# A change to a kernel

A Trainium2 kernel in raw Bass. Each change is traced through the code before it is run; then its result is given, and at the end why.

## The inputs

From the reference program:

~~~python
D_MODEL = 2048
BATCH = 1
SEQ = 256
DEPTH = 1
HEAD_DIM = 128
MOBA_HEADS = 8
MOBA_WIDTH = MOBA_HEADS * HEAD_DIM
MOBA_BLOCK = 256
MOBA_TOPK = 3
MOBA_Q_CHUNK = 16
DN_HEADS = 8
DN_WIDTH = DN_HEADS * HEAD_DIM
DN_CONV = 4
DN_CHUNK = 64
NORM_EPS = 1e-6
IN_SPLITS = (MOBA_WIDTH, MOBA_WIDTH, MOBA_WIDTH, MOBA_WIDTH,
             3 * DN_WIDTH, DN_WIDTH,
             DN_HEADS, DN_HEADS,
             D_MODEL, D_MODEL)
IN_WIDTH = sum(IN_SPLITS)
kernel_name = "moba_gated_deltanet_hybrid"
_drawn_inputs = setup_inputs
def setup_inputs(seed: int = 0) -> dict:
    key = jax.random.key(seed)
    ks = jax.random.split(key, 12)
    f32 = jnp.float32
    nrm = lambda k, shape, scale: jax.random.normal(k, shape, f32) * scale
    x = jax.random.normal(ks[0], (BATCH, SEQ, D_MODEL), f32)
    norm_gain = 1.0 + nrm(ks[1], (DEPTH, D_MODEL), 0.02)
    w_in = nrm(ks[2], (DEPTH, D_MODEL, IN_WIDTH), D_MODEL ** -0.5)
    conv_w = nrm(ks[3], (DEPTH, DN_CONV, 3 * DN_WIDTH), DN_CONV ** -0.5)
    a_log = jnp.log(jax.random.uniform(ks[4], (DEPTH, DN_HEADS), f32, 1.0, 16.0))
    dt = jnp.exp(jax.random.uniform(ks[5], (DEPTH, DN_HEADS), f32, math.log(1e-3), math.log(1e-1)))
    dt_bias = dt + jnp.log(-jnp.expm1(-dt))
    dn_norm_gain = 1.0 + nrm(ks[6], (DEPTH, HEAD_DIM), 0.02)
    w_branch_a = nrm(ks[7], (DEPTH, MOBA_WIDTH, D_MODEL), MOBA_WIDTH ** -0.5)
    w_branch_b = nrm(ks[8], (DEPTH, DN_WIDTH, D_MODEL), DN_WIDTH ** -0.5)
    w_out = nrm(ks[9], (DEPTH, D_MODEL, D_MODEL), D_MODEL ** -0.5)
    final_norm_gain = 1.0 + nrm(ks[10], (D_MODEL,), 0.02)
    return {"x": x, "norm_gain": norm_gain, "w_in": w_in, "conv_w": conv_w,
            "a_log": a_log, "dt_bias": dt_bias, "dn_norm_gain": dn_norm_gain,
            "w_branch_a": w_branch_a, "w_branch_b": w_branch_b, "w_out": w_out,
            "final_norm_gain": final_norm_gain}
def setup_inputs(seed=0):
    import zlib
    import numpy as np
    out = dict(_drawn_inputs(seed))
    spreads = {}
    factors = {'norm_gain': 4.98, 'dn_norm_gain': 8.0, 'final_norm_gain': 2.866}
    for name, (base, spread) in spreads.items():
        noise = np.random.default_rng([zlib.crc32(name.encode()), seed]).standard_normal(out[name].shape)
        drawn = base * np.exp(spread * noise) if base else spread * noise
        out[name] = __import__('jax').numpy.asarray(drawn.astype(out[name].dtype))
    for name, factor in factors.items():
        out[name] = (out[name] * factor).astype(out[name].dtype)
    return out
~~~

## The kernel

This version passes the check below. Parts that the changes do not touch are left out, as marked.

~~~python
from contextlib import ExitStack
import concourse.bass as bass
from concourse import mybir
ALU = mybir.AluOpType
ACT = mybir.ActivationFunctionType
AX_X = mybir.AxisListType.X
F32 = mybir.dt.float32
F32R = mybir.dt.float32r
P = 128
SEQ, D = 256, 2048
T = SEQ // P
KT = D // P
H = 8
W = H * P
CH = 512
OFF_A = 0
OFF_B = 4 * W
OFF_BETA = 8 * W
OFF_GATE = OFF_BETA + 2 * H
NG = 2 * D // CH
NC = D // CH
RING = 4
UK = 2
UNITS = 3 * KT // UK
SLOTS = 3 * KT
LEAD = 3
BU = H // UK
OU = KT // UK
FIRST_A = H * UNITS
FIRST_B = FIRST_A + NC * BU
FIRST_O = FIRST_B + NC * BU
LEVELS = 6
EPS = 1e-6
SCALE = float(P) ** -0.5
FAR = -1e30
C_CONV, C_G, C_CUM, C_BETA, C_REST, C_SLOPE, C_ALL = 0, 12, 14, 16, 18, 19, 20
XU = KT // UK
S_TURN, S_DEC, S_KK = 18, 20, 24
S_Y = [31, 35, 39, 43, 47, 51]
S_XY = [y + 1 for y in S_Y]
S_XT = [y - 1 for y in S_Y]
# ... lines 42 to 44 left out
M_TURN, M_QK, M_EXP, M_PT, M_PV, M_YT = 34, 37, 40, 42, 44, 47
def build(nc, x, norm_gain, w_in, conv_w, a_log, dt_bias, dn_norm_gain, w_a, w_b, w_out,
          final_gain, out):
    ctx = ExitStack()
    with ctx:
        def sb(name, shape, dt=F32):
            return ctx.enter_context(nc.sbuf_tensor(name, shape, dt))
        def sem(name):
            return ctx.enter_context(nc.semaphore(name))
# ... lines 54 to 56 left out
        xt_hi = sb("xt_hi", [P, KT, SEQ], F32R)
        xt_lo = sb("xt_lo", [P, KT, SEQ], F32R)
# ... lines 59 to 64 left out
        x_sb = gate[:, 0:NC, :, :].rearrange("p c t n -> p (c t n)").rearrange("p (t d) -> p t d", t=T)
        last = gate[:, NC + NC // 2, :, :]
        cols = sb("cols", [P, P])
        dn_gain = sb("dn_gain", [P, P])
        alog = sb("alog", [P, H])
        dtb = sb("dtb", [P, H])
        ident = sb("ident", [P, P])
# ... lines 72 to 85 left out
        half = sb("half", [P, 4])
# ... lines 87 to 89 left out
        sp = sb("sp", [P, 4, T, H])
# ... lines 91 to 98 left out
        rows = convs[:, 0:P]
# ... lines 100 to 130 left out
        pj = [ctx.enter_context(nc.psum_tensor(f"pj{i}", [P, T, CH], F32)) for i in range(2)]
        dn_ps = ctx.enter_context(nc.psum_tensor("dn_ps", [P, 2 * CH], F32))
        mo_ps = ctx.enter_context(nc.psum_tensor("mo_ps", [P, 2 * CH], F32))
        A, B = dn_ps[:, 0:CH], dn_ps[:, CH:2 * CH]
        C, E = mo_ps[:, 0:CH], mo_ps[:, CH:2 * CH]
# ... lines 136 to 138 left out
        x_landed = [sem(f"x_landed{i}") for i in range(XU)]
        first_landed, first_hi, first_lo = sem("first_landed"), sem("first_hi"), sem("first_lo")
        rows_landed, small_landed, wba_landed = sem("rows_landed"), sem("small_landed"), sem("wba_landed")
        const_made, ident_made, const_step = sem("const_made"), sem("ident_made"), sem("const_step")
        cols_turned, cols_ready = sem("cols_turned"), sem("cols_ready")
        x_turned, xt_hi_ready, xt_lo_ready = sem("x_turned"), sem("xt_hi_ready"), sem("xt_lo_ready")
        x_squared, x_squared_act, rx_mean, rx_ready = (sem(n) for n in (
# ... lines 146 to 186 left out
        def wait_chunk(eng, t, chunk, last_unit):
            if t == 0:
                eng.wait_ge(tile0_done, chunk + 1)
            else:
                eng.wait_ge(unit_used, last_unit + 1)
        def parts(number):
            spare = number - (FIRST_O + NC * OU - RING)
            if spare < 0:
                return w_hi[:, number % RING, :], w_lo[:, number % RING, :]
            cs = slice(spare % 2 * UK * CH, (spare % 2 + 1) * UK * CH)
            return tuple(m[:, :, :].rearrange("p h t -> p (h t)")[:, cs]
                         for m in ((ya_hi, ya_lo), (yb_hi, yb_lo))[spare // 2])
        @block.sync
        def _(sp):
            sp.dma_start(rows[0:96, :], conv_w.rearrange("j (b c) -> (j b) c", c=P)).then_inc(rows_landed, 16)
            sp.dma_start(rows[96:96 + KT, :], norm_gain.rearrange("(k c) -> k c", c=P)).then_inc(rows_landed, 16)
            def iteration(h, first):
                head_col = h * P if first else sp.snap(h * P)
                gate_col = OFF_GATE if first else sp.snap(h * CH + OFF_GATE)
                for j in range(UNITS):
                    slot = j % RING
                    if first:
                        for g in range(max(2 * j - 1, 0), min(2 * j + 1, XU)):
                            cs = slice(g * UK * P, (g + 1) * UK * P)
                            sp.dma_start(x_sb[:, :, cs], x[:, cs].rearrange("(t p) n -> p t n", p=P)
                                         ).then_inc(x_landed[g], 16)
                    used = None if first and j < RING else h * UNITS + j - RING + 1
                    k = (j % (KT // UK)) * UK
                    if used is not None:
                        sp.wait_ge(lo_ready, used)
                    for i in range(UK) if first and j == 0 else reversed(range(UK)):
                        r = slice((k + i) * P, (k + i + 1) * P)
                        dst = w_raw[:, slot, i * CH:(i + 1) * CH]
                        if j < UNITS // 3 * 2:
                            branch = 1 if j < UNITS // 3 else 0
                            dst = dst.rearrange("p (a n) -> p a n", a=4)
                            src = w_in[r, branch * 4 * W:(branch + 1) * 4 * W].rearrange(
                                "p (a w) -> p a w", a=4)[:, :, bass.ds(head_col, P)]
                        else:
                            src = w_in[r, bass.ds(gate_col, CH)]
                        landed = first_landed if first and j == 0 and i == 0 else w_landed[slot]
                        sp.dma_start(dst, src).then_inc(landed, 16)
                    if first and j == RING - 1:
                        sp.dma_start(wba[:, :].rearrange("p (k n) -> p k n", k=KT),
                                     w_in[:, OFF_BETA:OFF_GATE].rearrange("(k p) n -> p k n", p=P)
                                     ).then_inc(wba_landed, 16)
                        sp.dma_start(dn_gain[:, :], dn_norm_gain.rearrange("(a n) -> a n", a=1).to_broadcast([P, P])
                                     ).then_inc(small_landed, 16)
                        sp.dma_start(alog[:, :], a_log.rearrange("(a n) -> a n", a=1).to_broadcast([P, H])
                                     ).then_inc(small_landed, 16)
                        sp.dma_start(dtb[:, :], dt_bias.rearrange("(a n) -> a n", a=1).to_broadcast([P, H])
                                     ).then_inc(small_landed, 16)
            iteration(0, True)
            with sp.Fori(1, H) as h:
                iteration(h, False)
            def chunk(wmat, c, units, first_unit):
                col = c * CH if isinstance(c, int) else sp.snap(c * CH)
                for j in range(units):
                    slot = j % RING
                    sp.wait_ge(lo_ready, c * units + (first_unit + j - RING + 1))
                    for i in reversed(range(UK)):
                        k = UK * j + i
                        sp.dma_start(w_raw[:, slot, i * CH:(i + 1) * CH],
                                     wmat[k * P:(k + 1) * P, bass.ds(col, CH)]).then_inc(w_landed[slot], 16)
# ... lines 251 to 274 left out
        def _(pool):
# ... lines 276 to 306 left out
            pool.affine_select(out=far[:, P:3 * P], in_=sm[:, P:3 * P], compare_op=ALU.is_ge, fill=FAR, base=P,
                               pattern=[[-1, 2 * P]], channel_multiplier=1).then_inc(const_step, 1)
            done = 16
            for n in range(LEVELS):
                s = 2 << n
                blocks = own[:, n, :].rearrange("p (b c) -> p b c", c=s)
                pool.affine_select(out=blocks, in_=ones[:, :].rearrange("p (b c) -> p b c", c=s), compare_op=ALU.is_ge,
# ... lines 314 to 319 left out
            pool.wait_ge(const_step, done)
            pool.tensor_tensor(neg1[:, :], ident[:, :], own[:, 0, :], ALU.subtract).then_inc(const_step, 1)
            for n in range(LEVELS):
                wider = own[:, n + 1, :] if n + 1 < LEVELS else ones[:, :]
# ... lines 324 to 336 left out
            pool.wait_ge(const_step, done)
            pool.memset(half[:, 0:2], -0.5).then_inc(const_made, 1)
            def inv_sqrt(dst, src, n):
                return pool.tensor_tensor(dst, src, half[:, 0:n], ALU.pow)
            def output_norm(h):
                pool.wait_ge(o_mean, h + 1)
                inv_sqrt(ro[:, 1, :], ro[:, 0, :], T).then_inc(ro_ready, 1)
            def head(h, first):
                if not first:
                    output_norm(h - 1)
                if not first:
                    pool.wait_ge(conv_step, 12 * h)
                    pool.wait_ge(sm_ready, h)
                    pool.wait_ge(dsub_ready, 5 * h)
                    pool.wait_ge(weight_ready, h)
                row = tabs[:, bass.ds(h, 1), :]
                pool.tensor_copy(hs[:, 0:C_G], row[:, :, 0:C_G].rearrange("p a c -> p (a c)")).then_inc(taps_ready, 1)
                if first:
                    pool.wait_ge(tabs_ready, 9)
                pool.tensor_copy(hs[:, C_G:C_ALL], row[:, :, C_G:C_ALL].rearrange("p a c -> p (a c)")).then_inc(hs_ready, 1)
                pool.wait_ge(dn_z_ready, h + 1)
                pool.tensor_tensor(dn_z[:, :, :], dn_z[:, :, :],
                                   dn_gain[:, None, :].to_broadcast([P, T, P]), ALU.mult).then_inc(dn_zg_ready, 1)
                pool.wait_ge(norm_eps, h + 1)
                if not first:
                    pool.wait_ge(vb_ready, T * h)
                pool.tensor_tensor(kn[:, 3, :], kn[:, 0, :], half[:, 2:4], ALU.pow).then_inc(norm_ready, 1)
                pool.wait_ge(w_ready, h + 1)
                for n in range(LEVELS):
                    pool.tensor_tensor(mt[:, n, :], w[:, :], levels[:, n, :], ALU.mult).then_inc(mt_ready, 1)
                    pool.wait_ge(v_ready, (LEVELS + 1) * h + n + 1)
                    pool.tensor_tensor(xo[:, :], v[:, :], own[:, n, :], ALU.mult).then_inc(xo_ready, 1)
                pool.wait_ge(v_ready, (LEVELS + 1) * (h + 1))
                if not first:
                    pool.wait_ge(y1_done, h)
                for t, part in ((0, causal), (1, lower)):
                    pool.tensor_tensor(xf[:, t, :], v[:, :], part[:, :], ALU.mult).then_inc(xf_ready, 1)
            pool.wait_ge(rx_mean, 1)
            inv_sqrt(rx[:, 4:6], rx[:, 2:4], T).then_inc(rx_ready, 1)
            pool.wait_ge(tabs_pool, H)
            pool.wait_ge(tabs_ready, 3)
            pool.wait_ge(small_landed, 48)
            head(0, True)
            with pool.Fori(1, H) as h:
                head(h, False)
# ... lines 382 to 393 left out
        def _(pe):
            def keep_busy(n):
                for _ in range(n):
                    pe.transpose(pj[1][:, 1, 0:P], ident[:, :], ident[:, :])
            pe.wait_ge(ident_made, 1)
            keep_busy(10)
            pe.wait_ge(rows_landed, 32)
            pe.transpose(E[:, 0:96 + KT], rows[0:96 + KT, :], ident[0:96 + KT, 0:96 + KT]).then_inc(cols_turned, 1)
            banks = [A, B, C, E]
            def turn_x(g):
                pe.wait_ge(x_landed[g], 16)
                if g == 3:
                    pe.wait_ge(cols_ready, 1)
                if g >= 4:
                    pe.wait_ge(xt_lo_ready, 2 * (g - 3))
                for q in range(4):
                    k, t = 2 * g + q // 2, q % 2
                    mm = pe.transpose(banks[g % 4][:, q * P:(q + 1) * P], x_sb[:, t, k * P:(k + 1) * P], ident[:, :])
                mm.then_inc(x_turned, 1)
            def unit(slot, number, hi, lo, k0, bank, kt_all, free, between=None):
                pe.wait_ge(lo_ready, number + 1)
                for t in range(T):
                    if k0 == 0:
                        free(t)
                    for i in range(UK):
                        k = k0 + i
                        tok = slice(t * P, (t + 1) * P)
                        cs = slice(i * CH, (i + 1) * CH)
                        pe.matmul(bank[:, t, :], hi[:, k, tok], w_hi[:, slot, cs], start=(k == 0), stop=False)
                        pe.matmul(bank[:, t, :], hi[:, k, tok], w_lo[:, slot, cs], start=False, stop=False)
                        mm = pe.matmul(bank[:, t, :], lo[:, k, tok], w_hi[:, slot, cs], start=False,
                                       stop=(k == kt_all - 1))
                    if t == T - 1:
                        mm.then_inc(unit_used, 1)
                    elif k == kt_all - 1:
                        mm.then_inc(tile0_done, 1)
                    if between is not None:
                        between(t)
            def first_unit():
                keep_busy(4)
                turn_x(0)
                keep_busy(10)
                turn_x(1)
                keep_busy(6)
                for k in range(UK):
                    if k == 0:
                        pe.wait_ge(first_lo, 1)
                    else:
                        pe.wait_ge(lo_ready, 1)
                    pe.wait_ge(xt_lo_ready, k + 1)
                    for t in range(T):
                        tok = slice(t * P, (t + 1) * P)
                        cs = slice(k * CH, (k + 1) * CH)
                        pe.matmul(pj[0][:, t, :], xt_hi[:, k, tok], w_hi[:, 0, cs], start=(k == 0), stop=False)
                        pe.matmul(pj[0][:, t, :], xt_hi[:, k, tok], w_lo[:, 0, cs], start=False, stop=False)
                        mm = pe.matmul(pj[0][:, t, :], xt_lo[:, k, tok], w_hi[:, 0, cs], start=False, stop=False)
                mm.then_inc(unit_used, 1)
                turn_x(2)
                turn_x(3)
            def dn_step(s, h, first=False):
                if s == S_TURN:
                    pe.wait_ge(dn_nat_ready, T * h + T)
                    if not first:
                        pe.wait_ge(yb_lo_ready, h)
                    for p in range(3):
                        for t in range(T):
                            mm = pe.transpose(dn_ps[:, (p * T + t) * P:(p * T + t + 1) * P],
                                              dn_nat[:, t, p * P:(p + 1) * P], ident[:, :])
                    mm.then_inc(dn_turned, 1)
                if s == S_DEC:
                    pe.wait_ge(hs_ready, h + 1)
                    if not first:
                        pe.wait_ge(ya_ready, T * h)
                    for t in range(T):
                        mm = pe.matmul(E[:, t * P:(t + 1) * P], hs[:, C_G + t:C_G + t + 1].to_broadcast([P, P]),
                                       causal[:, :], start=True, stop=True)
                    mm.then_inc(dec_done, 1)
                if s == S_KK:
                    pe.wait_ge(convs_ready, 3 * (h + 1))
# ... lines 473 to 479 left out
                    for t in range(T):
                        mm = pe.transpose(E[:, t * P:(t + 1) * P], convs[:, t * P:(t + 1) * P], ident[:, :])
                    mm.then_inc(nat_done, 1)
                if s in S_XT:
                    pe.wait_ge(v_ready, (LEVELS + 1) * h + S_XT.index(s) + 1)
# ... lines 485 to 514 left out
            def mo_step(s, h, first=False):
                if s == M_TURN:
                    pe.wait_ge(mo_nat_ready, T * h + T)
                    pe.wait_ge(vb_ready, T * h + T)
                    for p in range(2):
                        for t in range(T):
                            mm = pe.transpose(C[:, (p * T + t) * P:(p * T + t + 1) * P],
                                              mo_nat[:, t, p * P:(p + 1) * P], ident[:, :])
                    mm.then_inc(mo_turned, 1)
                if s == M_QK:
                    pe.wait_ge(moT_ready, h + 1)
# ... lines 526 to 528 left out
                if s == M_PT:
                    pe.wait_ge(prob_ready, T * h + T)
                    for i in range(3):
                        mm = pe.transpose(C[:, i * P:(i + 1) * P], prob[:, i * P:(i + 1) * P], ident[:, :])
                    mm.then_inc(pt_done, 1)
                if s == M_PV:
                    pe.wait_ge(pt_ready, h + 1)
# ... lines 536 to 539 left out
                if s == M_YT:
                    pe.wait_ge(ya_ready, T * h + T)
                    for t in range(T):
                        mm = pe.transpose(C[:, t * P:(t + 1) * P], ya[:, t, :], ident[:, :])
                    mm.then_inc(yaT_done, 1)
            def beta_decay_inputs():
                pe.wait_ge(const_made, 1)
                pe.wait_ge(wba_hi_ready, 1)
                pe.wait_ge(wba_lo_ready, 2)
                n = 2 * H
                for k in range(KT):
                    pe.matmul(E[0:2 * n, 0:SEQ], wba_parts[:, k, :, :].rearrange("p e n -> p (e n)"), xt_hi[:, k, :],
                              start=(k == 0), stop=False)
                    mm = pe.matmul(E[0:n, 0:SEQ], wba_parts[:, k, 0, :], xt_lo[:, k, :], start=False, stop=(k == KT - 1))
                mm.then_inc(ba_done, 1)
            def beta_decay_turned():
                pe.wait_ge(baT_ready, 1)
                n = 2 * H
                for t in range(T):
                    mm = pe.matmul(C[:, t * n:(t + 1) * n], baT[:, t * P:(t + 1) * P], fold[:, :], start=True, stop=True)
                mm.then_inc(ba_turned, 1)
            def cumulate():
                pe.wait_ge(g_ready, 1)
                pe.wait_ge(beta_ready, 2)
                g = gl[:, :, :].rearrange("p t h -> p (t h)")
                pe.matmul(C[:, 64:64 + T * H], causal[:, :], g, start=True, stop=True)
                pe.matmul(C[:, 128:128 + T * H], ones[:, :], g, start=True, stop=True)
                pe.matmul(C[:, 192:192 + H], causal_flip[:, :], gl[:, 1, :], start=True, stop=True)
                pe.matmul(C[:, 256:256 + H], flip[:, :], beta[:, 1, :], start=True, stop=True).then_inc(cum_done, 1)
            def iteration(h, first):
                for j in range(1 if first else 0, UNITS):
                    c = j // (KT // UK)
                    k0 = (j % (KT // UK)) * UK
                    def free(t, c=c):
                        if c == 0:
                            if not first:
                                pe.wait_ge(gate_ready, T * h - T + t + 1)
                        if c == 1 and not first:
                            pe.wait_ge(mo_nat_ready, T * h - T + t + 1)
                        if c == 2:
                            pe.wait_ge(dn_nat_ready, T * h + t + 1)
                    if first and j < XU:
                        pe.wait_ge(xt_lo_ready, UK * j + UK)
                    def between(t, j=j):
                        s = T * j + t
                        if not first:
                            dn_step(s + SLOTS, h - 1)
                        dn_step(s, h, first)
                        mo_step(s, h, first)
                        if first and s == 2 * XU - 2:
                            beta_decay_turned()
                        if first and s == 2 * XU + 1:
                            cumulate()
                    unit(j % RING, h * UNITS + j, xt_hi, xt_lo, k0, pj[c % 2], KT, free, between)
                    if first and j + 3 < XU:
                        turn_x(j + 3)
                    if first and j == XU - 2:
                        beta_decay_inputs()
            first_unit()
# ... lines 599 to 603 left out
                    def free(t):
                        if number == 0:
                            pe.wait_ge(gate_ready, T * (H - 1) + t + 1)
                        elif number == 1:
                            pe.wait_ge(mo_nat_ready, T * H)
                        else:
                            pe.wait_ge(a_gated, T * (number - 2) + t + 1)
                    def between(t, j=j):
                        dn_step(dn + T * j + t + SLOTS, H - 1)
# ... lines 613 to 617 left out
            def turn_merged(c):
                pe.wait_ge(merged, T * c + T)
                ps = [dn_ps, mo_ps][c % 2]
                if c >= 2:
                    pe.wait_ge(mT_lo_ready, 2 * (c - 1))
                for half in range(2):
                    for q in range(4):
                        i, t = 2 * half + q // 2, q % 2
                        mm = pe.transpose(ps[:, (4 * half + q) * P:(4 * half + q + 1) * P],
                                          gate[:, NC + c, t, i * P:(i + 1) * P], ident[:, :])
                    mm.then_inc(mT_done, 1)
            for c in range(NC):
                def free(t, c=c):
                    if c < 2:
                        pe.wait_ge(a_gated, T * (c + 2) + t + 1)
                    else:
                        pe.wait_ge(b_gated, T * (c - 2) + t + 1)
# ... lines 635 to 641 left out
                def free(t, c=c):
                    if c < 2:
                        pe.wait_ge(b_gated, T * (c + 2) + t + 1)
                    else:
                        pe.wait_ge(sum_ready, T * (c - 2) + t + 1)
# ... lines 647 to 654 left out
            for t in range(T):
                pe.wait_ge(sum_ready, T * (c - 2) + t + 1)
                tok = slice(t * P, (t + 1) * P)
                for k in range(KT):
# ... lines 659 to 666 left out
                    if t == T - 1 and k % UK == UK - 1:
                        mm.then_inc(unit_used, 1)
                    elif k == KT - 1:
                        mm.then_inc(tile0_done, 1)
        @block.scalar
        def _(act):
            def split(slot, number, landed, first=False):
                act.wait_ge(w_landed[slot], landed - 16 if slot == 0 else landed)
                if not first:
                    act.wait_ge(unit_used, number - RING + 1)
                act.activation(w_hi[:, slot, :], w_raw[:, slot, :], ACT.Copy).then_inc(hi_ready, 1)
            act.wait_ge(ident_made, 1)
            act.activation(fr[:, 0, 0:1], ident[:, 0:1], ACT.Copy).then_inc(table_loaded, 1)
            act.wait_ge(cols_ready, 1)
            x_banks = [A, B, C, E]
            for g in range(XU):
                act.wait_ge(x_turned, g + 1)
                for k in (2 * g, 2 * g + 1):
                    act.activation(xt_hi[:, k, :], x_banks[g % 4][:, (k % 2) * SEQ:(k % 2 + 1) * SEQ], ACT.Copy,
                                   scale=cols[:, 96 + k:97 + k]).then_inc(xt_hi_ready, 1)
                    if k == 0:
                        act.wait_ge(first_landed, 16)
                        act.activation(w_hi[:, 0, 0:CH], w_raw[:, 0, 0:CH], ACT.Copy).then_inc(first_hi, 1)
                    if k == 1:
                        act.wait_ge(w_landed[0], 16)
                        act.activation(w_hi[:, 0, CH:], w_raw[:, 0, CH:], ACT.Copy).then_inc(hi_ready, 1)
                if g > 0:
                    split(g % RING, g, (g // RING + 1) * 32, g < RING)
            def start_stats():
                act.wait_ge(wba_landed, 16)
                act.activation(wba_parts[:, :, 0, :], wba[:, :].rearrange("p (k n) -> p k n", k=KT),
                               ACT.Copy).then_inc(wba_hi_ready, 1)
                act.activation(gate[:, NC:NC + NC // 2, :, :].rearrange("p c t n -> p (c t n)"), x_sb[:, 0, :], ACT.Square,
                               accum_out=rx[:, 0:1]).then_inc(x_squared_act, 1)
            def tables():
                act.wait_ge(ba_done, 1)
                act.activation(baT[:, :], E[0:4 * H, 0:SEQ], ACT.Copy).then_inc(baT_ready, 1)
                act.wait_ge(rx_ready, 1)
                act.wait_ge(ba_turned, 1)
                for t in range(T):
                    act.activation(ba[:, t, :], C[:, t * 2 * H:(t + 1) * 2 * H], ACT.Copy,
                                   scale=rx[:, 4 + t:5 + t]).then_inc(ba_ready, 1)
                act.wait_ge(ba_ready, T)
                act.activation(ba[:, :, 0:H], ba[:, :, 0:H], ACT.Exp, scale=-1.0).then_inc(beta_exp, 1)
                act.wait_ge(tab_step, 2)
                act.activation(sp[:, 1, :, :], sp[:, 1, :, :], ACT.Exp).then_inc(tab_act, 1)
                act.wait_ge(small_landed, 48)
                act.activation(alog[:, :], alog[:, :], ACT.Exp).then_inc(tab_act, 1)
                act.wait_ge(tab_act, 2)
                act.activation(sp[:, 2, :, :], sp[:, 1, :, :], ACT.Ln, bias=ones[:, 0:1]).then_inc(tab_act, 1)
            def dn_step(s, h, first=False):
# ... lines 718 to 730 left out
                if s == S_KK - 1:
# ... lines 732 to 735 left out
                    act.activation(convs[:, 2 * P:].rearrange("p (a n) -> p a n", n=P)[:, 0:4:3, :],
                                   conv[:, 1:3, SEQ - 1:P - 1:-1], ACT.Silu).then_inc(convs_ready, 1)
                    act.activation(convs[:, 3 * P:5 * P].rearrange("p (a n) -> p a n", n=P),
                                   conv[:, 1:3, 0:P], ACT.Silu).then_inc(convs_ready, 1)
# ... lines 740 to 808 left out
            def gates(h, t):
                wait_chunk(act, t, 3 * h + 2, UNITS * h + UNITS - 1)
                act.activation(gate[:, bass.ds(h, 1), t, :].rearrange("p a n -> p (a n)"), pj[0][:, t, :],
                               ACT.Copy, scale=rx[:, 4 + t:5 + t]).then_inc(gate_ready, 1)
            def iteration(h, first):
                for s in range(SLOTS):
                    if first and s == 2 * XU - 6:
                        start_stats()
                    if first and s == 2 * XU - 1:
                        tables()
                    if not first:
                        dn_step(s + SLOTS, h - 1)
                    dn_step(s, h, first)
                    mo_step(s, h, first)
                    if s == SLOTS - 2:
                        gates(h, 0)
                    if s == SLOTS - 1:
                        gates(h, 1)
                    n = s // 2 + LEAD
                    if s % 2 == (1 if s >= SLOTS - 2 else 0) and not (first and n < XU):
                        split(n % RING, h * UNITS + n, (h * (UNITS // RING) + n // RING + 1) * 32)
# ... lines 830 to 832 left out
            def tail_split(n):
                if n < FIRST_O + NC * OU - RING:
                    split(n % RING, n, (n // RING + 1) * 32)
                else:
                    slot = n % RING
                    act.wait_ge(w_landed[slot], (n // RING + 1) * 32 - (16 if slot == 0 else 0))
                    act.activation(parts(n)[0], w_raw[:, slot, :], ACT.Copy).then_inc(hi_ready, 1)
# ... lines 840 to 849 left out
            def merged_hi(c):
                ps = [dn_ps, mo_ps][c % 2]
                for half in range(2):
                    act.wait_ge(mT_done, 2 * c + half + 1)
                    act.activation(xt_hi[:, 4 * c + 2 * half:4 * c + 2 * half + 2, :].rearrange("p k t -> p (k t)"),
                                   ps[:, half * CH:(half + 1) * CH], ACT.Copy).then_inc(mT_hi_ready, 1)
# ... lines 856 to 859 left out
            def squares(c):
                for t in range(T):
                    act.wait_ge(sum_ready, T * c + t + 1)
                    if T * c + t >= 2:
                        act.wait_ge(f_squared, T * c + t - 1)
                    act.activation(sq[:, t, :], gate[:, c, t, :], ACT.Square,
                                   accum_out=fs[:, t, c:c + 1]).then_inc(f_squared, 1)
# ... lines 867 to 874 left out
            act.wait_ge(fr_ready, T)
            act.activation(gate[:, 0, 1, :], gate[:, 0, 1, :], ACT.Copy, scale=fr[:, 2, 1:2]).then_inc(y_act, 1)
        @block.vector
        def _(dve):
            def split(slot, number, first=False):
                dve.wait_ge(hi_ready, number + 1)
                dve.tensor_tensor(w_lo[:, slot, :], w_raw[:, slot, :], w_hi[:, slot, :].bitcast(F32),
                                  ALU.subtract).then_inc(lo_ready, 1)
            dve.wait_ge(cols_turned, 1)
            dve.tensor_copy(cols[:, 0:96 + KT], E[:, 0:96 + KT]).then_inc(cols_ready, 1)
            dve.wait_ge(cols_ready, 1)
            x_banks = [A, B, C, E]
            for g in range(XU):
                dve.wait_ge(xt_hi_ready, 2 * g + 2)
                for k in (2 * g, 2 * g + 1):
                    src = x_banks[g % 4][:, (k % 2) * SEQ:(k % 2 + 1) * SEQ]
                    dve.scalar_tensor_tensor(out=xt_lo[:, k, :], in0=src, scalar=cols[:, 96 + k:97 + k],
                                             in1=xt_hi[:, k, :].bitcast(F32), op0=ALU.mult,
                                             op1=ALU.subtract).then_inc(xt_lo_ready, 1)
                    if k < UK:
                        dve.wait_ge(*((first_hi, 1) if k == 0 else (hi_ready, 1)))
                        cs = slice(k * CH, (k + 1) * CH)
                        dve.tensor_tensor(w_lo[:, 0, cs], w_raw[:, 0, cs], w_hi[:, 0, cs].bitcast(F32),
                                          ALU.subtract).then_inc(first_lo if k == 0 else lo_ready, 1)
                if g > 0:
                    split(g % RING, g)
            def start_stats():
                dve.wait_ge(const_made, 1)
                taps = cols[:, 0:96].rearrange("p (j a h) -> p h a j", j=4, a=3)
                for a in range(3):
                    dve.tensor_copy(tabs[:, :, C_CONV + 4 * a:C_CONV + 4 * a + 4], taps[:, :, a, :]).then_inc(tabs_ready, 1)
                dve.wait_ge(wba_hi_ready, 1)
                dve.tensor_tensor(wba_parts[:, :, 1, :], wba[:, :].rearrange("p (k n) -> p k n", k=KT),
                                  wba_parts[:, :, 0, :].bitcast(F32), ALU.subtract).then_inc(wba_lo_ready, 1)
                n = 2 * H
                dve.tensor_tensor(fold[:, :], ident[0:2 * n, 0:n], ident[0:2 * n, n:2 * n], ALU.add).then_inc(wba_lo_ready, 1)
                dve.tensor_tensor_reduce(gate[:, NC + NC // 2:2 * NC, :, :].rearrange("p c t n -> p (c t n)"),
                                         x_sb[:, 1, :], x_sb[:, 1, :], 1.0, 0.0, ALU.mult,
                                         ALU.add, rx[:, 1:2]).then_inc(x_squared, 1)
                dve.wait_ge(x_squared, 1)
                dve.wait_ge(x_squared_act, 1)
                dve.tensor_scalar(rx[:, 2:4], rx[:, 0:2], 1.0 / D, EPS, ALU.mult, ALU.add).then_inc(rx_mean, 1)
            def tables():
                dve.wait_ge(ba_ready, T)
                dve.wait_ge(small_landed, 48)
                dve.tensor_tensor(sp[:, 0, :, :], ba[:, :, H:2 * H], dtb[:, None, :].to_broadcast([P, T, H]),
                                  ALU.add).then_inc(tab_step, 1)
                dve.wait_ge(tab_step, 1)
                dve.scalar_tensor_tensor(out=sp[:, 1, :, :], in0=sp[:, 0, :, :], scalar=-1.0, in1=sp[:, 0, :, :],
                                         op0=ALU.mult, op1=ALU.min).then_inc(tab_step, 1)
                dve.wait_ge(beta_exp, 1)
                dve.tensor_scalar(ba[:, :, 0:H], ba[:, :, 0:H], 1.0, None, ALU.add).then_inc(beta_ready, 1)
                dve.wait_ge(beta_ready, 1)
                dve.reciprocal(beta[:, :, :], ba[:, :, 0:H]).then_inc(beta_ready, 1)
                dve.wait_ge(tab_act, 3)
                dve.scalar_tensor_tensor(out=sp[:, 3, :, :], in0=sp[:, 0, :, :], scalar=0.0, in1=sp[:, 2, :, :],
                                         op0=ALU.max, op1=ALU.add).then_inc(tab_step, 1)
                dve.wait_ge(tab_step, 3)
                dve.scalar_tensor_tensor(out=gl[:, :, :], in0=sp[:, 3, :, :], scalar=-1.0,
                                         in1=alog[:, None, :].to_broadcast([P, T, H]), op0=ALU.mult,
                                         op1=ALU.mult).then_inc(g_ready, 1)
            def tables_cumulated():
                dve.wait_ge(cum_done, 1)
                c0 = C[:, 64:64 + T * H].rearrange("p (t h) -> p t h", t=T)
                dve.tensor_copy(cum[:, 0, :, :], c0).then_inc(cum_ready, 1)
                dve.wait_ge(cum_ready, 1)
                dve.tensor_tensor(cum[:, 1, :, :], C[:, 128:128 + T * H].rearrange("p (t h) -> p t h", t=T),
                                  cum[:, 0, :, :], ALU.subtract).then_inc(cum_ready, 1)
                dve.wait_ge(g_ready, 1)
                dve.wait_ge(cum_ready, 2)
                dve.tensor_copy(tabs[:, :, C_G:C_G + T].rearrange("p h t -> p t h"), gl[:, :, :]).then_inc(tabs_ready, 1)
                dve.tensor_copy(tabs[:, :, C_CUM], cum[:, 0, 0, :]).then_inc(tabs_ready, 1)
                dve.tensor_copy(tabs[:, :, C_CUM + 1], C[:, 192:192 + H]).then_inc(tabs_ready, 1)
                dve.tensor_copy(tabs[:, :, C_BETA], beta[:, 0, :]).then_inc(tabs_ready, 1)
                dve.tensor_copy(tabs[:, :, C_BETA + 1], C[:, 256:256 + H]).then_inc(tabs_ready, 1)
                dve.tensor_copy(tabs[:, :, C_REST], cum[:, 1, 0, :]).then_inc(tabs_ready, 1)
# ... lines 951 to 1085 left out
            def iteration(h, first):
                for s in range(SLOTS):
                    if first and s == 2 * XU - 6:
                        start_stats()
                    if first and s == 2 * XU - 1:
                        tables()
                    if first and s == 2 * XU:
                        tables_cumulated()
                    if not first:
                        dn_step(s + SLOTS, h - 1)
                    dn_step(s, h, first)
                    mo_step(s, h, first)
                    n = s // 2 + LEAD
                    if s % 2 == 0 and not (first and n < XU):
                        split(n % RING, h * UNITS + n)
# ... lines 1101 to 1103 left out
            def tail_split(n):
                if n < FIRST_O + NC * OU - RING:
                    split(n % RING, n)
                else:
                    dve.wait_ge(hi_ready, n + 1)
                    hi, lo = parts(n)
                    dve.tensor_tensor(lo, w_raw[:, n % RING, :], hi.bitcast(F32), ALU.subtract).then_inc(lo_ready, 1)
            def gate_a(c):
                for t in range(T):
                    wait_chunk(dve, t, 3 * H + c, FIRST_A + BU * c + BU - 1)
                    dve.wait_ge(sig_ready, c + 1)
                    dve.tensor_tensor(gate[:, c, t, :], gate[:, c, t, :], pj[c % 2][:, t, :], ALU.mult).then_inc(a_gated, 1)
            def gate_b(c):
                for t in range(T):
                    wait_chunk(dve, t, 3 * H + NC + c, FIRST_B + BU * c + BU - 1)
                    g = gate[:, NC + c, t, :]
                    dve.tensor_tensor(g, g, pj[c % 2][:, t, :], ALU.mult).then_inc(b_gated, 1)
                    dve.wait_ge(b_gated, T * c + t + 1)
                    dve.tensor_tensor(g, g, gate[:, c, t, :], ALU.add).then_inc(merged, 1)
# ... lines 1123 to 1129 left out
            def merged_lo(c):
                ps = [dn_ps, mo_ps][c % 2]
                for half in range(2):
                    dve.wait_ge(mT_hi_ready, 2 * c + half + 1)
                    ks = slice(4 * c + 2 * half, 4 * c + 2 * half + 2)
                    dve.tensor_tensor(xt_lo[:, ks, :].rearrange("p k t -> p (k t)"), ps[:, half * CH:(half + 1) * CH],
                                      xt_hi[:, ks, :].rearrange("p k t -> p (k t)").bitcast(F32),
                                      ALU.subtract).then_inc(mT_lo_ready, 1)
# ... lines 1138 to 1145 left out
            def residual(c, t):
                dve.wait_ge(x_again[c], 16)
                wait_chunk(dve, t, 3 * H + 2 * NC + c, FIRST_O + OU * c + OU - 1)
                g = gate[:, c, t, :]
                dve.tensor_tensor(g, g, pj[c % 2][:, t, :], ALU.add).then_inc(sum_ready, 1)
# ... lines 1151 to 1176 left out
_INS = ['x', 'norm_gain', 'w_in', 'conv_w', 'a_log', 'dt_bias', 'dn_norm_gain', 'w_branch_a', 'w_branch_b',
        'w_out', 'final_norm_gain']
def kernel(**inputs):
# ... lines 1180 to 1185 left out
    for name in _INS:
# ... lines 1187 to 1190 left out
        args.append(nc.dram_tensor(f"in_{name}_dram", a.shape, _mybir.dt.from_np(a.dtype), kind="ExternalInput").ap())
    o = nc.dram_tensor("out_dram", (SEQ, D), F32, kind="ExternalOutput").ap()
# ... lines 1193 to 1196 left out
~~~

## The check

Each version is built for the chip and then run in the instruction-level simulator with its race detector on. The run must end, and the outputs must be finite and agree with the reference within bounds. A version can fail by a data race, a semaphore race, a deadlock, NaN or inf, wrong values, a read of memory that it has not written, or a refusal by the build. The simulator fills memory that was never written with NaN and refuses most reads of bytes that still belong to an earlier tile.

## Change 1, to the kernel above

~~~diff
--- before.py
+++ after.py
@@ -139,6 +139,7 @@
         x_landed = [sem(f"x_landed{i}") for i in range(XU)]
         first_landed, first_hi, first_lo = sem("first_landed"), sem("first_hi"), sem("first_lo")
         rows_landed, small_landed, wba_landed = sem("rows_landed"), sem("small_landed"), sem("wba_landed")
+        gain_row_landed = sem("gain_row_landed")
         const_made, ident_made, const_step = sem("const_made"), sem("ident_made"), sem("const_step")
         cols_turned, cols_ready = sem("cols_turned"), sem("cols_ready")
         x_turned, xt_hi_ready, xt_lo_ready = sem("x_turned"), sem("xt_hi_ready"), sem("xt_lo_ready")
@@ -189,6 +190,9 @@
                 eng.wait_ge(tile0_done, chunk + 1)
             else:
                 eng.wait_ge(unit_used, last_unit + 1)
+        def x_bank(k):
+            bank = pj[1][:, 0, :] if k == 1 else [A, B, C, E][k // 2 % 4]
+            return bank[:, 0:SEQ] if k < 2 else bank[:, k % 2 * SEQ:(k % 2 + 1) * SEQ]
         def parts(number):
             spare = number - (FIRST_O + NC * OU - RING)
             if spare < 0:
@@ -198,18 +202,15 @@
                          for m in ((ya_hi, ya_lo), (yb_hi, yb_lo))[spare // 2])
         @block.sync
         def _(sp):
-            sp.dma_start(rows[0:96, :], conv_w.rearrange("j (b c) -> (j b) c", c=P)).then_inc(rows_landed, 16)
-            sp.dma_start(rows[96:96 + KT, :], norm_gain.rearrange("(k c) -> k c", c=P)).then_inc(rows_landed, 16)
             def iteration(h, first):
                 head_col = h * P if first else sp.snap(h * P)
                 gate_col = OFF_GATE if first else sp.snap(h * CH + OFF_GATE)
                 for j in range(UNITS):
                     slot = j % RING
-                    if first:
-                        for g in range(max(2 * j - 1, 0), min(2 * j + 1, XU)):
-                            cs = slice(g * UK * P, (g + 1) * UK * P)
-                            sp.dma_start(x_sb[:, :, cs], x[:, cs].rearrange("(t p) n -> p t n", p=P)
-                                         ).then_inc(x_landed[g], 16)
+                    if first and j < XU:
+                        cs = slice(j * UK * P, (j + 1) * UK * P)
+                        sp.dma_start(x_sb[:, :, cs], x[:, cs].rearrange("(t p) n -> p t n", p=P)
+                                     ).then_inc(x_landed[j], 16)
                     used = None if first and j < RING else h * UNITS + j - RING + 1
                     k = (j % (KT // UK)) * UK
                     if used is not None:
@@ -226,16 +227,23 @@
                             src = w_in[r, bass.ds(gate_col, CH)]
                         landed = first_landed if first and j == 0 and i == 0 else w_landed[slot]
                         sp.dma_start(dst, src).then_inc(landed, 16)
-                    if first and j == RING - 1:
+                        if first and j == 0 and i == 0:
+                            sp.dma_start(rows[96:96 + KT, :], norm_gain.rearrange("(k c) -> k c", c=P)
+                                         ).then_inc(rows_landed, 16)
+                            sp.dma_start(rows[0:96, :], conv_w.rearrange("j (b c) -> (j b) c", c=P)
+                                         ).then_inc(rows_landed, 16)
+                    if first and j == 5:
                         sp.dma_start(wba[:, :].rearrange("p (k n) -> p k n", k=KT),
                                      w_in[:, OFF_BETA:OFF_GATE].rearrange("(k p) n -> p k n", p=P)
                                      ).then_inc(wba_landed, 16)
-                        sp.dma_start(dn_gain[:, :], dn_norm_gain.rearrange("(a n) -> a n", a=1).to_broadcast([P, P])
-                                     ).then_inc(small_landed, 16)
+                    if first and j == 6:
                         sp.dma_start(alog[:, :], a_log.rearrange("(a n) -> a n", a=1).to_broadcast([P, H])
                                      ).then_inc(small_landed, 16)
                         sp.dma_start(dtb[:, :], dt_bias.rearrange("(a n) -> a n", a=1).to_broadcast([P, H])
                                      ).then_inc(small_landed, 16)
+                    if first and j == 8:
+                        sp.dma_start(dn_gain[:, :], dn_norm_gain.rearrange("(a n) -> a n", a=1).to_broadcast([P, P])
+                                     ).then_inc(gain_row_landed, 16)
             iteration(0, True)
             with sp.Fori(1, H) as h:
                 iteration(h, False)
@@ -307,6 +315,7 @@
             pool.affine_select(out=far[:, P:3 * P], in_=sm[:, P:3 * P], compare_op=ALU.is_ge, fill=FAR, base=P,
                                pattern=[[-1, 2 * P]], channel_multiplier=1).then_inc(const_step, 1)
             done = 16
+            pool.wait_ge(first_lo, 1)
             for n in range(LEVELS):
                 s = 2 << n
                 blocks = own[:, n, :].rearrange("p (b c) -> p b c", c=s)
@@ -355,6 +364,7 @@
                     pool.wait_ge(tabs_ready, 9)
                 pool.tensor_copy(hs[:, C_G:C_ALL], row[:, :, C_G:C_ALL].rearrange("p a c -> p (a c)")).then_inc(hs_ready, 1)
                 pool.wait_ge(dn_z_ready, h + 1)
+                pool.wait_ge(gain_row_landed, 16)
                 pool.tensor_tensor(dn_z[:, :, :], dn_z[:, :, :],
                                    dn_gain[:, None, :].to_broadcast([P, T, P]), ALU.mult).then_inc(dn_zg_ready, 1)
                 pool.wait_ge(norm_eps, h + 1)
@@ -371,11 +381,12 @@
                     pool.wait_ge(y1_done, h)
                 for t, part in ((0, causal), (1, lower)):
                     pool.tensor_tensor(xf[:, t, :], v[:, :], part[:, :], ALU.mult).then_inc(xf_ready, 1)
+            pool.wait_ge(const_made, 1)
             pool.wait_ge(rx_mean, 1)
             inv_sqrt(rx[:, 4:6], rx[:, 2:4], T).then_inc(rx_ready, 1)
             pool.wait_ge(tabs_pool, H)
             pool.wait_ge(tabs_ready, 3)
-            pool.wait_ge(small_landed, 48)
+            pool.wait_ge(small_landed, 32)
             head(0, True)
             with pool.Fori(1, H) as h:
                 head(h, False)
@@ -399,7 +410,6 @@
             keep_busy(10)
             pe.wait_ge(rows_landed, 32)
             pe.transpose(E[:, 0:96 + KT], rows[0:96 + KT, :], ident[0:96 + KT, 0:96 + KT]).then_inc(cols_turned, 1)
-            banks = [A, B, C, E]
             def turn_x(g):
                 pe.wait_ge(x_landed[g], 16)
                 if g == 3:
@@ -408,7 +418,7 @@
                     pe.wait_ge(xt_lo_ready, 2 * (g - 3))
                 for q in range(4):
                     k, t = 2 * g + q // 2, q % 2
-                    mm = pe.transpose(banks[g % 4][:, q * P:(q + 1) * P], x_sb[:, t, k * P:(k + 1) * P], ident[:, :])
+                    mm = pe.transpose(x_bank(k)[:, t * P:(t + 1) * P], x_sb[:, t, k * P:(k + 1) * P], ident[:, :])
                 mm.then_inc(x_turned, 1)
             def unit(slot, number, hi, lo, k0, bank, kt_all, free, between=None):
                 pe.wait_ge(lo_ready, number + 1)
@@ -434,7 +444,6 @@
                 turn_x(0)
                 keep_busy(10)
                 turn_x(1)
-                keep_busy(6)
                 for k in range(UK):
                     if k == 0:
                         pe.wait_ge(first_lo, 1)
@@ -449,7 +458,6 @@
                         mm = pe.matmul(pj[0][:, t, :], xt_lo[:, k, tok], w_hi[:, 0, cs], start=False, stop=False)
                 mm.then_inc(unit_used, 1)
                 turn_x(2)
-                turn_x(3)
             def dn_step(s, h, first=False):
                 if s == S_TURN:
                     pe.wait_ge(dn_nat_ready, T * h + T)
@@ -543,7 +551,6 @@
                         mm = pe.transpose(C[:, t * P:(t + 1) * P], ya[:, t, :], ident[:, :])
                     mm.then_inc(yaT_done, 1)
             def beta_decay_inputs():
-                pe.wait_ge(const_made, 1)
                 pe.wait_ge(wba_hi_ready, 1)
                 pe.wait_ge(wba_lo_ready, 2)
                 n = 2 * H
@@ -559,6 +566,7 @@
                     mm = pe.matmul(C[:, t * n:(t + 1) * n], baT[:, t * P:(t + 1) * P], fold[:, :], start=True, stop=True)
                 mm.then_inc(ba_turned, 1)
             def cumulate():
+                pe.wait_ge(const_made, 1)
                 pe.wait_ge(g_ready, 1)
                 pe.wait_ge(beta_ready, 2)
                 g = gl[:, :, :].rearrange("p t h -> p (t h)")
@@ -582,6 +590,8 @@
                         pe.wait_ge(xt_lo_ready, UK * j + UK)
                     def between(t, j=j):
                         s = T * j + t
+                        if first and t == 0 and j + 2 < XU:
+                            turn_x(j + 2)
                         if not first:
                             dn_step(s + SLOTS, h - 1)
                         dn_step(s, h, first)
@@ -591,8 +601,6 @@
                         if first and s == 2 * XU + 1:
                             cumulate()
                     unit(j % RING, h * UNITS + j, xt_hi, xt_lo, k0, pj[c % 2], KT, free, between)
-                    if first and j + 3 < XU:
-                        turn_x(j + 3)
                     if first and j == XU - 2:
                         beta_decay_inputs()
             first_unit()
@@ -678,11 +686,10 @@
             act.wait_ge(ident_made, 1)
             act.activation(fr[:, 0, 0:1], ident[:, 0:1], ACT.Copy).then_inc(table_loaded, 1)
             act.wait_ge(cols_ready, 1)
-            x_banks = [A, B, C, E]
             for g in range(XU):
                 act.wait_ge(x_turned, g + 1)
                 for k in (2 * g, 2 * g + 1):
-                    act.activation(xt_hi[:, k, :], x_banks[g % 4][:, (k % 2) * SEQ:(k % 2 + 1) * SEQ], ACT.Copy,
+                    act.activation(xt_hi[:, k, :], x_bank(k), ACT.Copy,
                                    scale=cols[:, 96 + k:97 + k]).then_inc(xt_hi_ready, 1)
                     if k == 0:
                         act.wait_ge(first_landed, 16)
@@ -710,7 +717,7 @@
                 act.activation(ba[:, :, 0:H], ba[:, :, 0:H], ACT.Exp, scale=-1.0).then_inc(beta_exp, 1)
                 act.wait_ge(tab_step, 2)
                 act.activation(sp[:, 1, :, :], sp[:, 1, :, :], ACT.Exp).then_inc(tab_act, 1)
-                act.wait_ge(small_landed, 48)
+                act.wait_ge(small_landed, 32)
                 act.activation(alog[:, :], alog[:, :], ACT.Exp).then_inc(tab_act, 1)
                 act.wait_ge(tab_act, 2)
                 act.activation(sp[:, 2, :, :], sp[:, 1, :, :], ACT.Ln, bias=ones[:, 0:1]).then_inc(tab_act, 1)
@@ -883,12 +890,10 @@
             dve.wait_ge(cols_turned, 1)
             dve.tensor_copy(cols[:, 0:96 + KT], E[:, 0:96 + KT]).then_inc(cols_ready, 1)
             dve.wait_ge(cols_ready, 1)
-            x_banks = [A, B, C, E]
             for g in range(XU):
-                dve.wait_ge(xt_hi_ready, 2 * g + 2)
                 for k in (2 * g, 2 * g + 1):
-                    src = x_banks[g % 4][:, (k % 2) * SEQ:(k % 2 + 1) * SEQ]
-                    dve.scalar_tensor_tensor(out=xt_lo[:, k, :], in0=src, scalar=cols[:, 96 + k:97 + k],
+                    dve.wait_ge(xt_hi_ready, k + 1 if g == 0 else 2 * g + 2)
+                    dve.scalar_tensor_tensor(out=xt_lo[:, k, :], in0=x_bank(k), scalar=cols[:, 96 + k:97 + k],
                                              in1=xt_hi[:, k, :].bitcast(F32), op0=ALU.mult,
                                              op1=ALU.subtract).then_inc(xt_lo_ready, 1)
                     if k < UK:
@@ -899,7 +904,6 @@
                 if g > 0:
                     split(g % RING, g)
             def start_stats():
-                dve.wait_ge(const_made, 1)
                 taps = cols[:, 0:96].rearrange("p (j a h) -> p h a j", j=4, a=3)
                 for a in range(3):
                     dve.tensor_copy(tabs[:, :, C_CONV + 4 * a:C_CONV + 4 * a + 4], taps[:, :, a, :]).then_inc(tabs_ready, 1)
@@ -916,7 +920,7 @@
                 dve.tensor_scalar(rx[:, 2:4], rx[:, 0:2], 1.0 / D, EPS, ALU.mult, ALU.add).then_inc(rx_mean, 1)
             def tables():
                 dve.wait_ge(ba_ready, T)
-                dve.wait_ge(small_landed, 48)
+                dve.wait_ge(small_landed, 32)
                 dve.tensor_tensor(sp[:, 0, :, :], ba[:, :, H:2 * H], dtb[:, None, :].to_broadcast([P, T, H]),
                                   ALU.add).then_inc(tab_step, 1)
                 dve.wait_ge(tab_step, 1)
@@ -934,6 +938,7 @@
                                          in1=alog[:, None, :].to_broadcast([P, T, H]), op0=ALU.mult,
                                          op1=ALU.mult).then_inc(g_ready, 1)
             def tables_cumulated():
+                dve.wait_ge(const_made, 1)
                 dve.wait_ge(cum_done, 1)
                 c0 = C[:, 64:64 + T * H].rearrange("p (t h) -> p t h", t=T)
                 dve.tensor_copy(cum[:, 0, :, :], c0).then_inc(cum_ready, 1)
~~~

### Trace

1. Hunks in order.
 - New semaphore `gain_row_landed`.
 - New `x_bank(k)`: k=0 is A[0:256], k=1 is `pj[1][:, 0, 0:256]`, later pairs use B, C, E, A and so on.
 - SP: `x` pieces go one per unit; `rows` follows the first weight piece; `wba` moves to j=5, `alog`/`dtb` to j=6, `dn_gain` to j=8 on the new semaphore.
 - Pool: waits `first_lo` before the level masks, `gain_row_landed` before the `dn_gain` read, `const_made` before `inv_sqrt`; `small_landed` becomes 32.
 - PE: uses `x_bank`; `keep_busy(6)` goes; `turn_x(3..7)` move into `between` of units 1 to 5; `const_made` moves from `beta_decay_inputs` to `cumulate`.
 - ACT: uses `x_bank`; `small_landed` 32.
 - DVE: waits `xt_hi_ready` per k in group 0; `const_made` moves from `start_stats` to `tables_cumulated`; `small_landed` 32.

2. Banks of group 0. `pj[1]` is [128, 2, 512] fp32, 4 KiB per partition, so t=0 and t=1 are separate 2 KiB banks. `keep_busy` writes `pj[1][:, 1, 0:P]`, while k=1 sits in t=0. Could PE's second `keep_busy(10)` collide with ACT or DVE reading k=1? The banks differ, so it cannot. `turn_x(1)` meanwhile writes B.

3. Does DVE collide with ACT now that it starts after one `xt_hi_ready`? At value 1 ACT has finished A; it next reads `w_raw` in SBUF, then `pj[1]` t=0. DVE reads A. For k=1 DVE waits for 2, when ACT is done with that bank and goes on to B. The PSUM page of the Trainium skill makes two engines on one bank and quadrant an error, reads included; splitting A from `pj[1]` avoids it. For g≥1 both halves wait for 2g+2 (4 for group 1, 16 for group 7), after ACT's last read of that bank. Each `scalar_tensor_tensor` has one PSUM tensor input, with `xt_hi` and `cols` in SBUF, which is legal.

4. Next writers. `turn_x(4)` to A waits `xt_lo_ready` 2; `turn_x(5)` to B waits 4; `turn_x(6)` to C waits 6; `turn_x(7)` to E waits 8. Each value covers both k of the group four earlier, and each xt_lo was preceded by its xt_hi. E holds the `cols` transpose until `cols_ready`, which `turn_x(3)` awaits. `pj[1]` t=0 is next written at unit 8 (c=1), where `free` does nothing on the first head. Is that open? Unit 1 already waited `xt_lo_ready` 4, past the k=1 read. Closed.

5. PE flow by hand. `first_unit` turns groups 0, 1, multiplies k=0, 1, then turns group 2. Unit 1 needs `lo_ready` 2 and `xt_lo_ready` 4: group 1. Its t=0 turns group 3. Unit 2 needs 6: group 2, already turned; its t=0 turns group 4. Unit 5 needs 12: group 5, turned in unit 3; it turns group 7, as 5+2=7<8. Unit 7 needs 16: group 7. No unit waits for a group turned later. The turn between t=0 and t=1 of a unit touches no `pj[0]` bank, so accumulation survives.

6. ACT's loop: `split(4)` waits `unit_used` 1, `split(7)` waits 4. Group 7 needs turn_x(7) in unit 5, which needs `lo_ready` 6, from split(5), itself before group 6. No cycle.

7. SP. Piece j of `x` is queued before unit j's `lo_ready` wait but after that of unit j-1. x[7] follows unit 6's wait for 3; unit 5 on PE has already required 6. `wba` follows a wait for 2, `alog`/`dtb` for 3, `dn_gain` for 5. All are reached before their consumers can block the chain: DVE produces `lo_ready` 8 before its `start_stats`. `rows` totals 32, both DMAs issued before any SP wait.

8. `small_landed` now has two increments, 32. The printed waits on ACT, DVE and Pool are all 32. `dn_gain` has its own full 16, awaited by Pool just before the multiply, the only printed reader. A left-out wait is not visible.

9. Pool's `first_lo` wait: that signal needs ACT's `first_hi`, PE's turn, `rows_landed` and `ident_made`. Could Pool block its own `ident_made`? Its increment is in left-out lines; the masks after the wait are a loop over `own`, and `neg1` then reads `ident`, so `ident` belongs to earlier construction. The exact increment line is unprinted.

10. `const_made` out of `start_stats`. That stage reads `cols`, `wba`, `ident`, `x_sb`. `ident` is ordered for DVE through `cols_turned`, whose PE chain began with `ident_made`. `fold` is made there. The taps fill columns 0 to 11 of `tabs`; the sixteen-plus later columns have other writers, and the Pool's `tabs_pool` count of H suggests the slope column. Whether gate scratch is aliased by a Pool constant is in left-out definitions.

11. Does `inv_sqrt` lose its order after `half`? Previously `rx_mean` implied it. The new `pool.wait_ge(const_made, 1)` sits directly in front; the memset increments it.

12. Does ACT read `ones` for Ln safely? `tables` waits `rx_ready`, which Pool raises after `const_made`. DVE's `tables` waits `ba_ready`, after ACT's `rx_ready`. PE's `beta_decay_turned` reads only `baT` and `fold`; `fold` was covered by `wba_lo_ready` 2. `cumulate` reads `causal`, `ones`, `flip` after its own `const_made`. DVE's later steps follow `tables_cumulated` at s=16, PE's follow s=17, and `S_TURN` is 18. Chunk 0 is only complete after s=15, so no printed mask user comes earlier.

13. `beta_decay_inputs` after unit 6 overwrites E (group 7) and reads all of `xt_lo`. `wba_lo_ready` 2 comes from DVE after its whole x loop; the PSUM page states the VectorE queue is strict FIFO, and DVE reads of E precede those increments. ACT's `wba_hi_ready` likewise follows its reads of E.
 C at s=14 follows too: group 6 was consumed in the same loops.

14. Tail of the chain. ACT's `split(10)` at s=14 waits `unit_used` 7, raised by unit 6 before beta. `tables` at s=15 answers PE's `baT_ready` wait in unit 7. `cumulate` in unit 8 needs DVE's `g_ready` at s=15, with `lo_ready` 9 given at s=10. DVE waits `cum_done` at s=16, before split(11). No circular wait.

15. Weighing: nothing printed fails. The riskiest new access is k=1 in `pj[1][:, 0]`, closed by `pe.wait_ge(xt_lo_ready, UK * j + UK)` and by the separate bank. Residual doubt lies in left-out constant construction and aliases behind the dropped `const_made` wait. The forecast is a pass.

Verdict before the run: it passes the check (chance of passing: 86 in 100).

### Result

The version passed the check. It also gave the right result on a Trainium2 chip.

## Why change 1 passed

A near version failed with a data race:

~~~text
RaceCondition: Single-core race (core 0)
READ(half) without proper synchronization with prior op WRITE(half) which is Pool instruction #62, but this READ is only synchronized with Pool instructions through #53.
Prior Instruction I-777 :  PL Memset wait:S[const_step]>=47 out=[dt.float32@half_set:[[4, 128], [1, 2]]] mode=Const constant=3204448256  update:S[const_made]++1
Current Instruction I-779 :  PL TensorTensor wait:S[rx_mean]>=1 out=[dt.float32@rx_set+4:[[6, 128], [1, 2]]] in=[dt.float32@rx_set+2:[[6, 128], [1, 2]], dt.float32@half_set:[[4, 128], [1, 2]]] op=AluOpType.pow  update:S[rx_ready]++1
~~~

From that version to this one:

~~~diff
--- before.py
+++ after.py
@@ -382,4 +382,5 @@
                 for t, part in ((0, causal), (1, lower)):
                     pool.tensor_tensor(xf[:, t, :], v[:, :], part[:, :], ALU.mult).then_inc(xf_ready, 1)
+            pool.wait_ge(const_made, 1)
             pool.wait_ge(rx_mean, 1)
             inv_sqrt(rx[:, 4:6], rx[:, 2:4], T).then_inc(rx_ready, 1)
~~~

The weak place is the first `inv_sqrt` on Pool, which reads `half[:, 0:2]`. In the starting kernel, DVE's `start_stats` opened with `dve.wait_ge(const_made, 1)`, so Pool's wait on `rx_mean` also carried the completion of the memset of `half`. The change drops that DVE wait, after which `rx_mean` no longer implies it. The added `pool.wait_ge(const_made, 1)`, directly before `pool.wait_ge(rx_mean, 1)`, restores the order.

The near version lacks only that line. Its message names the pair: memset I-777 (Pool #62), which updates `const_made`, and TensorTensor I-779, which waits on `rx_mean` alone and is synchronized with Pool only through #53.

The deciding rule comes from the message: Pool program order alone does not order this read after this write. The GPSIMD page warns of a reader on partitions that a different core wrote. Here both operands span 128 partitions, likely from the same start, so each core would read its own bytes, and that warning does not by itself predict harm. The near version on a chip: not run.

PE and DVE regain the dropped order at `cumulate` and `tables_cumulated`; ACT's `Ln` read of `ones` follows `rx_ready`, now behind Pool's wait.

The trace in hindsight. The forecast was right. Step 11 decided the real risk: it saw that `rx_mean` had implied the order and that the new Pool wait replaces it, which is exactly the near version's fault. Step 15 nevertheless named the k=1 bank as the riskiest access.

Step 10 is false where it says "sixteen-plus later columns": `C_ALL` is 20 and the taps fill 0 to 11, so eight remain, 12 to 19.

Step 10 also guesses that `tabs_pool` is the slope column, and leaves gate aliases to left-out lines. Step 9 infers where `ident_made` is raised, also left out. The pass settles that the `first_lo` wait causes no hang, and that no alias gave a race in the simulator.

To carry over. When a wait is dropped or moved on one engine, check which other engines got their order through its later increments, including Pool reading a constant that Pool itself wrote, and look for a direct wait on the writer's semaphore.
